# A change to a kernel

A Trainium2 kernel in raw Bass. Each change is traced through the code before it is run; then its result is given, and at the end why.

## The inputs

From the reference program:

~~~python
D_MODEL = 1024
BATCH = 1
SEQ = 1024
DEPTH = 2
N_EVEN = (DEPTH + 1) // 2
N_ODD = DEPTH // 2
DN_ALPHA = (2.0 * DEPTH) ** 0.25
DN_BETA = (8.0 * DEPTH) ** -0.25
RNN_WIDTH = D_MODEL // 2
RNN_HEADS = 8
RNN_HEAD_DIM = RNN_WIDTH // RNN_HEADS
CONV_WIDTH = 4
RG_C = 8.0
MLA_HEADS = 8
MLA_NOPE = 64
MLA_ROPE = 32
MLA_V = 64
MLA_Q_RANK = D_MODEL // 4
MLA_KV_RANK = D_MODEL // 8
MLA_WIDTH = MLA_HEADS * MLA_V
ROPE_THETA = 10000.0
Q_BLOCK = 128
AB_WIDTH = RNN_WIDTH + MLA_WIDTH
AB_IN = RNN_WIDTH + AB_WIDTH + MLA_Q_RANK + MLA_KV_RANK + MLA_ROPE
SSD_INNER = 2 * D_MODEL
SSD_HEAD_DIM = 64
SSD_HEADS = SSD_INNER // SSD_HEAD_DIM
SSD_GROUPS = 4
SSD_STATE = 128
SSD_CHUNK = 128
SSD_CONV_DIM = SSD_INNER + 2 * SSD_GROUPS * SSD_STATE
SSD_IN = SSD_INNER + SSD_CONV_DIM + SSD_HEADS
DEPTH_2 = 1
MIX_WIDTH = D_MODEL
ATTN_WIDTH = MIX_WIDTH // 2
SSM_WIDTH = MIX_WIDTH - ATTN_WIDTH
HEAD_DIM = 64
N_HEADS = ATTN_WIDTH // HEAD_DIM
BLOCK = 128
SSM_GROUP = 16
D_FF = 2816
def setup_inputs(seed=0):
    out = dict(first_inputs(seed))
    for name, value in second_inputs(seed + 1).items():
        if name != "x":
            out[name + "_2"] = value
    return out
def setup_inputs(seed=0):
    import zlib
    import numpy as np
    out = dict(_drawn_inputs(seed))
    spreads = {}
    factors = {'ab_conv_b': 2.693,
     'ab_gate_a_b': 8.0,
     'ab_gate_x_b': 8.0,
     'mla_q_norm': 8.0,
     'mla_kv_norm': 8.0,
     'ssd_conv_b': 4.148,
     'a_re_2': 200.0,
     'b_glu_2': 23.167,
     'ffn2_post_g_2': 3.542,
     'a_im_2': 33.296,
     'log_dt_2': 37.944,
     'b_re_2': 45.32,
     'b_im_2': 46.936,
     'c_re_2': 45.472,
     'c_im_2': 46.256}
    for name, (base, spread) in spreads.items():
        noise = np.random.default_rng([zlib.crc32(name.encode()), seed]).standard_normal(out[name].shape)
        drawn = base * np.exp(spread * noise) if base else spread * noise
        out[name] = __import__('jax').numpy.asarray(drawn.astype(out[name].dtype))
    for name, factor in factors.items():
        out[name] = (out[name] * factor).astype(out[name].dtype)
    return out
~~~

## The kernel

This version passes the check below. Parts that the changes do not touch are left out, as marked.

~~~python
from contextlib import ExitStack
import numpy as np
import concourse.bass as bass
from concourse import mybir
ACT = mybir.ActivationFunctionType
ALU = mybir.AluOpType
AX = mybir.AxisListType
F32 = mybir.dt.float32
F32R = mybir.dt.float32r
BF16 = mybir.dt.bfloat16
I32 = mybir.dt.int32
S = 1024
D = 1024
HALF = 512
# ... lines 15 to 25 left out
NORM_AT = CONST_AT + 7 * 1024
SMALL_AT = NORM_AT - 512
WORK_AT = NORM_AT + 14 * 1024
# ... lines 29 to 31 left out
        self.sem = sem
# ... lines 33 to 54 left out
        for i, (_, signals) in enumerate(self.items):
# ... lines 56 to 72 left out
        self.sem = sem
        self.n = 0
    def dma(self, queue, out, in_, *after):
        self.n += 16
        sem = self.sem
        if out.dtype == F32R:
            out, in_ = out.bitcast(F32), in_.bitcast(F32)
        elif in_.dtype == F32R:
            in_ = in_.bitcast(F32)
        queue(lambda e: e.dma_start(out, in_).then_inc(sem, 16), *after)
        return (self, self.n)
# ... lines 84 to 87 left out
        self.free = []
class Buf:
    def __init__(self, t, pages, free, by_page=()):
        self.by_page = by_page
        self.t = t
        self.pages = pages
        self.free = free
        self.ready = []
    def __getitem__(self, key):
        return self.t[key]
def flat(*tokens):
    out = []
    for t in tokens:
        if t is None:
            continue
        if isinstance(t, list):
            out += flat(*t)
        else:
            out.append(t)
    return out
def op(method):
    return lambda *a, **k: lambda e: method(e, *a, **k)
tt = op(lambda e, *a, **k: e.tensor_tensor(*a, **k))
# ... lines 111 to 146 left out
    at, n = {}, 0
    for name, k in sizes:
        at[name] = (n, k)
# ... lines 150 to 154 left out
        self.hi = hi
        self.lo = lo
        self.ready = ready
class Program:
    def __init__(self, nc, ctx, io, plan, kept):
        self.nc = nc
        self.io = io
# ... lines 162 to 165 left out
        self.PE, self.DV, self.AC, self.PO, self.SP, self.AD = (
            Queue(self.semaphore(n)) for n in ("pe", "dve", "act", "pool", "sp", "actdma"))
        ps = self.keep("ps", lambda: ctx.enter_context(nc.psum_tensor("ps", [128, 4096], F32)))
        self.ps = ps
        self.bank = [Bank(ps[:, 512 * i:512 * (i + 1)], i) for i in range(8)]
# ... lines 171 to 178 left out
        self.raw = [self.at(f"raw{i}", [128, 8, 128], F32, RAW_AT + 4096 * i) for i in range(NRAW)]
# ... lines 180 to 193 left out
    def semaphore(self, name):
        return self.keep("sem_" + name, lambda: self.ctx.enter_context(self.nc.semaphore("s_" + name)))
    def dmasem(self, name):
        if name not in self.dmasems:
            self.dmasems[name] = DmaSem(self.semaphore("d_" + name))
        return self.dmasems[name]
    def at(self, name, shape, dt, offset):
        make = lambda: (self.nc.alloc_sbuf_tensor_at(name, shape, dt, offset=offset), shape, dt, offset)
        got = self.keep(name, make)
        assert got[1:] == (shape, dt, offset), name
        return got[0]
    def take(self, name, shape, dt, kb):
        n = 1
        for s in shape[1:]:
            n *= s
        t = self.at(name, shape, dt, WORK_AT + kb * 1024)
        pages = range(kb, kb - (-n * (2 if dt == BF16 else 4) // 1024))
        assert pages[-1] < WORK_KB, (name, kb)
        free, by_page = [], []
        for p in pages:
            assert self.page[p] is not None, (name, p)
            free += [t for t in self.page[p] if t not in free]
            by_page.append(self.page[p])
            self.page[p] = None
        return Buf(t, pages, free, by_page)
    def give(self, buf, *tokens):
        for p in buf.pages:
            assert self.page[p] is None
            self.page[p] = flat(*tokens)
    def take_small(self, name, shape):
        return self.at(name, shape, F32, SMALL_AT)
    def load(self):
        n = self.loaded
        s = n % NRAW
        name, _ = self.plan[n]
        free = self.split_done[n - NRAW] if n >= NRAW else None
        self.rawsem[s].dma(self.SP, self.raw[s][:, :, :].rearrange("p a b -> p (a b)"), self.io["units"][self.row[name]], free)
        self.loaded += 1
    def split(self, n):
        (s, free), r = self.slots.pop(0), n % NRAW
        name, gain = self.plan[n]
        raw, hi, lo = self.raw[r], self.whi[s], self.wlo[s]
        came = (self.rawsem[r], 16 * (n // NRAW + 1))
        if gain is None:
            ths = []
            for half in (slice(0, 4), slice(4, 8)):
                ths.append(self.AC(act(hi[:, half, :], raw[:, half, :], ACT.Copy), came, free))
            for half, th in zip((slice(0, 4), slice(4, 8)), ths):
                tl = self.DV(tt(lo[:, half, :], raw[:, half, :], hi[:, half, :].bitcast(F32), ALU.subtract), came, free, th)
        elif gain[1] == 1:
            g = self.col(gain[0])
            th = self.AC(act(hi[:, :, :], raw[:, :, :], ACT.Copy, scale=g), came, free, self.cols_ready)
            tl = self.DV(stt(lo[:, :, :], raw[:, :, :], g, hi[:, :, :].bitcast(F32), ALU.mult, ALU.subtract), came, free, th, self.cols_ready)
        elif gain[1] == 2:
            th, tl = [], []
            for k in range(2):
                g = self.col(gain[0] + k)
                half = slice(4 * k, 4 * (k + 1))
                th.append(self.AC(act(hi[:, half, :], raw[:, half, :], ACT.Copy, scale=g), came, free, self.cols_ready))
                tl = self.DV(stt(lo[:, half, :], raw[:, half, :], g, hi[:, half, :].bitcast(F32), ALU.mult, ALU.subtract), came, free, th[k], self.cols_ready)
            th = th[-1]
        else:
            ths = []
            for k in range(8):
                g = self.col(gain[0] + k)
                ths.append(self.AC(act(hi[:, k, :], raw[:, k, :], ACT.Copy, scale=g), came, free, self.cols_ready))
            for k in range(8):
                g = self.col(gain[0] + k)
                tl = self.DV(stt(lo[:, k, :], raw[:, k, :], g, hi[:, k, :].bitcast(F32), ALU.mult, ALU.subtract), came, free, ths[k], self.cols_ready)
            th = ths[-1]
        self.split_done.append([th, tl])
        self.units.append(Unit(hi, lo, [th, tl], s))
# ... lines 266 to 295 left out
    def col(self, c, rows=slice(0, 128)):
# ... lines 297 to 306 left out
    def constants(self):
# ... lines 308 to 332 left out
        self.small_n = 0
        self.small_free = [[], [], [], []]
# ... lines 335 to 340 stand in the diff
        self.rb_free = [[], []]
        self.rb_ready = [[], []]
# ... lines 343 to 345 left out
    def load_constants(self):
        io = self.io
        sem = [self.dmasem(f"const{i}") for i in range(5)]
        self.cols_ready = sem[0].dma(self.SP, self.cols[:, :], io["cols"])
        self.ident_ready = sem[1].dma(self.SP, self.ident[:, :], io["ident"])
        self.sel_ready = sem[2].dma(self.SP, self.sel[:, :], io["sel"])
        self.tri_ready = sem[3].dma(self.SP, self.tri[:, :], io["tri"])
        self.first_mask_ready = sem[4].dma(self.SP, self.first_mask[:, :], io["ssd_mask"])
    def derive_constants(self):
        DV = self.DV
        t1 = DV(copy(self.mask_b[:, :], self.first_mask[:, :]), self.first_mask_ready)
        t2 = DV(copy(self.ident_b[:, :], self.ident[:, :]), self.ident_ready)
# ... lines 358 to 387 left out
    def rstd(self, state, n, eps, bank, out, after_out, tok=None, after_tok=()):
        PE, DV, AC = self.PE, self.DV, self.AC
# ... lines 390 to 399 left out
        b.free = [t]
        t = DV(ts(y.bitcast(I32), v.bitcast(I32), -0.5, 1597463007.0, op0=ALU.mult, op1=ALU.add), t)
        for _ in range(3):
# ... lines 403 to 408 left out
        for _ in range(self.rate):
# ... lines 410 to 416 left out
        b.free = [tc]
        return (tc, ttok) if tok is not None else tc
    def new_x(self, h, k, x, ready, square, bias=None):
        cut = slice(HALF * h, HALF * (h + 1))
        hi, lo = self.XH[:, k, cut], self.XL[:, k, cut]
# ... lines 422 to 435 left out
        cut = slice(HALF * h, HALF * (h + 1))
        self.xsum[h][k] = self.DV(tt(self.XS[:, k, cut], self.XH[:, k, cut].bitcast(F32), self.XL[:, k, cut].bitcast(F32), ALU.add), self.xready[h][k], *after)
    def new_xs(self, h, tile, square):
        out, before = [], None
# ... lines 440 to 463 left out
    def load_x(self, square_wanted, beside):
        io = self.io
        buf = [self.take(f"xin{h}", [128, 8, HALF], F32, [26, 53][h]) for h in range(2)]
        came = []
        for h in range(2):
# ... lines 469 to 472 left out
            for k in range(8):
                x = io["x"][128 * k:128 * (k + 1), HALF * h:HALF * (h + 1)]
                came.append(self.dmasem(f"xin{8 * h + k}").dma(self.SP, buf[h][:, k, :], x, buf[h].free))
        for h in range(2):
# ... lines 477 to 485 left out
            else:
                self.give(buf[h], self.drain(gen))
# ... lines 488 to 504 left out
        for _ in range(n * self.rate):
# ... lines 506 to 510 left out
    def drain_beside(self):
        while self.beside:
            self.tick()
    END = object()
    def layernorm(self, h, v, vready, total, g, b, bank, square, done):
        PE, DV, AC = self.PE, self.DV, self.AC
        rb = self.rb[h]
        ps = bank()
        tp = PE(mm(ps.ap, self.ones[:, :], self.acc[total["acc"]][:, :], start=True, stop=True), ps.free, total["ready"], self.ones_ready)
        self.sum_taken(total, tp)
        tm = AC(act(rb[:, :], ps.ap, ACT.Copy, scale=-1.0 / D), tp, self.rb_free[h])
        ps.free = [tm]
# ... lines 523 to 555 left out
    def post_norm(self, h, y, ready, n, gain, bank, square, done, last=False):
        DV = self.DV
        cut = slice(HALF * h, HALF * (h + 1))
# ... lines 559 to 569 left out
        if last:
            out = []
            for k in range(8):
                a, t2, _ = tile(k)
                out.append(self.dmasem(f"out{h}{k}").dma(self.SP, self.io["out"][128 * k:128 * (k + 1), cut], a, t2))
# ... lines 575 to 588 left out
    def project(self, unit, h, bank, M=128):
        cut = slice(HALF * h, HALF * (h + 1))
# ... lines 591 to 594 left out
    def half_tile(self, unit, h, bank, part, M=128):
        cut = slice(HALF * h, HALF * (h + 1))
# ... lines 597 to 604 left out
    def rope_tables(self, box):
        DV, AC = self.DV, self.AC
        R = slice(64, 128)
        cs = self.cs = self.take("cs", [128, S], F32, 0)
        pos = self.take("pos", [128, S], I32, 17)
        k = self.take("turns", [128, S], F32, 21)
# ... lines 611 to 617 stand in the diff
        t = DV(copy(k[R, :], pos[R, :]), t, k.free)
        yield
# ... lines 620 to 633 left out
        tk = t
# ... lines 635 to 643 left out
        t1 = DV(fill(cs[0:64, :], -float(np.float32(96.0) ** np.float32(-0.5))), cs.free)
        cs.ready = [t, t1]
# ... lines 646 to 650 left out
        DV = self.DV
# ... lines 652 to 662 left out
    def ab_columns(self, box):
        DV, AC = self.DV, self.AC
        d = self.dcols
        c, _ = self.columns["gate_a_b"]
        t = DV(ts(d[:, 0:8], self.cols[:, c:c + 8], 0.5, None, op0=ALU.mult), self.cols_ready)
        self.half_bias = [t]
        c, _ = self.columns["lam"]
        lam = self.cols[:, c:c + 4]
        neg, ex, z, z2, sp = d[:, 8:12], d[:, 12:16], d[:, 16:20], d[:, 20:24], d[:, 24:28]
        t1 = DV(ts(neg, lam, -1.0, None, op0=ALU.mult), self.cols_ready)
        t = DV(tt(ex, lam, neg, ALU.min), t1)
        yield
        t = AC(act(ex, ex, ACT.Exp), t)
        yield
        t = yield from self.log1p(sp, ex, (z, z2), [t])
        yield
        t = DV(stt(sp, neg, 0.0, sp, ALU.max, ALU.add), t)
        t = DV(ts(d[:, 28:32], sp, -4.0, None, op0=ALU.mult), t)
        t = DV(ts(d[:, 32:36], sp, 4.0, None, op0=ALU.mult), t)
        self.decay_ready = [t]
        box.append(True)
# ... lines 684 to 687 left out
    def ab_layer(self, square):
        PE, DV, AC, PO, SP, io = self.PE, self.DV, self.AC, self.PO, self.SP, self.io
# ... lines 690 to 696 stand in the diff
        xr = [Buf(both[:, i], [], both.free) for i in range(2)]
        ckvh, ckvl = self.take("ckvh", [128, S], F32R, 37), self.take("ckvl", [128, S], F32R, 41)
        cq = self.take("cq", [128, 2, S], F32, 45)
        ckv = self.take("ckv", [128, S], F32, 79)
# ... lines 701 to 704 left out
        tkvn, tq, tqn = [[], []], [[None, None], [None, None]], [[], []]
        sq_q = [None, None]
        units = {}
        for h in range(2):
# ... lines 709 to 713 left out
            for n in ("ckv", "cq0", "cq1"):
# ... lines 715 to 723 left out
                else:
                    j = int(n[2])
                    t1 = tq[h][j] = AC(act(cq[:, j, cut], bank.ap, ACT.Copy), tp, cq.free)
                    if j == 0:
                        sq_q[h] = sums()
                    t2 = self.add_square(bank.ap, sq_q[h], tp)
                bank.free = [t1, t2]
# ... lines 731 to 736 stand in the diff
            self.beside.append(self.latent(h, [(cq, 0, cqh, cql), (cq, 1, cqh, cql)], sq_q[h], 256, tq[h], tqn[h]))
        xr_ready = [None] * 4
        xr_ready[0] = self.drain_with(self.rnn_in(0, xr[0], gemm))
        scale = -float(np.float32(96.0) ** np.float32(-0.5))
        kt = [self.take(f"kt{i}", [128, HALF], F32, 67 + 2 * i) for i in range(3)]
        krs = [[self.take(f"krs{h}{i}", [128, HALF], F32R, [[73, 75], [77, 83]][h][i]) for i in range(2)] for h in range(2)]
        unit = self.unit(("ab", "kr"))
        kr_saved = []
        for h in range(2):
# ... lines 746 to 748 left out
            A, B = slice(64, 96), slice(96, 128)
# ... lines 750 to 753 left out
            t3 = DV(tt(s[A, :], a[A, :], b[A, :], ALU.add), t1, t2, s.free)
# ... lines 755 to 759 left out
            for i, (x, t) in enumerate(((hi, t5), (lo, t6))):
                t = self.dmasem(f"krs{h}{i}").dma(SP, io["s_kr"][i, :, cut], x[64:128, :], t)
# ... lines 762 to 775 left out
        self.beside.append(self.rglru(both, xr, xr_ready, gates))
        xr_ready[1] = self.drain_with(self.rnn_in(1, xr[1], gemm))
        tkvn, tqn = [flat(*x) for x in tkvn], [flat(*x) for x in tqn]
# ... lines 779 to 870 stand in the diff
        cut = slice(HALF * h, HALF * (h + 1))
        yield
# ... lines 873 to 876 left out
        for src, j, hi, lo in tiles:
# ... lines 878 to 882 left out
            t3 = self.DV(tt(ll, s, hh.bitcast(F32), ALU.subtract), t2, lo.free)
# ... lines 884 to 907 left out
    def rglru(self, both, xr, xr_ready, unit):
        PE, DV, AC, SP = self.PE, self.DV, self.AC, self.SP
# ... lines 910 to 918 left out
        ysem = [self.dmasem(f"yr{g}") for g in range(2)]
        free = [flat(*[gens[g][n].free for n in ("xc", "xch", "xcl", "ta")]) for g in range(2)]
        cfree = list(free)
        split = {}
# ... lines 923 to 949 left out
        ti = self.take("ti", [128, S], F32, 4)
        tifree = ti.free
        none = iter(())
# ... lines 953 to 958 stand in the diff
            b = gens[i % 2]
            xc, xch, xcl, a, z, ta = (b[n] for n in ("xc", "xch", "xcl", "a", "z", "ta"))
# ... lines 961 to 963 left out
            A, B = d[:, 28 + i:29 + i], d[:, 32 + i:33 + i]
# ... lines 965 to 984 left out
            yield
# ... lines 986 to 996 stand in the diff
                t = DV(stt(xc[:, cut], z[:, cut], 1.0, bank.ap, ALU.add, ALU.mult), t, t_i)
# ... lines 998 to 1009 left out
    def attention(self, ops, passes, table, ybuf, filler, finish, whole):
        PE, DV, AC = self.PE, self.DV, self.AC
        LEAD, LAG = 6, 2
        Pb = self.take(f"{ybuf}P", [128, 36, 128], F32, 45)
        P = [Pb[:, i * (i + 1) // 2:(i + 1) * (i + 2) // 2, :].rearrange("p a b -> p (a b)") for i in range(8)]
# ... lines 1015 to 1026 left out
        ready = {}
        later = []
        groups = [(hd, m, g) for hd in range(8) for m in range(4) for g in range(m + 1)]
        due = {}
        for hd in range(8):
            for i in range(8):
                due.setdefault(10 * hd - LEAD + (i * (i + 1) // 2 * 10) // 36, []).append((hd, i))
        def scores(hd, i):
# ... lines 1035 to 1039 left out
            for c in range(0, nk, 512):
                width = min(512, nk - c)
                dst = self.ps[:, 512 * b0 + c:512 * b0 + c + width]
# ... lines 1043 to 1063 left out
        def turn(k):
            hd, m, g = groups[k]
            bank, s = self.bank[6 + k % 2], k % NPT
            for kb in range(2):
                for w in range(2):
                    i, kt = 2 * m + w, 2 * g + kb
                    src = self.zero[:, :] if kt > i else P[i][:, 128 * kt:128 * (kt + 1)]
                    t = PE(tr(bank.ap[:, 256 * kb + 128 * w:256 * kb + 128 * (w + 1)], src, self.ident[:, :]),
                           bank.free, ready[hd, m], self.ident_ready, self.zero_ready)
            ptile = bank.ap.rearrange("p (a b) -> p a b", a=2)
            if g == m:
                pfree[2 * m] = pfree[2 * m + 1] = [t]
            if plain(k):
                th = AC(act(ptf[s][:, :, :], ptile, ACT.Copy), t, ptfree[s])
                bank.free = [th]
                return [th]
            th = AC(act(pth[s][:, :, :], ptile, ACT.Copy), t, ptfree[s])
            tl = DV(tt(ptl[s][:, :, :], ptile, pth[s][:, :, :].bitcast(F32), ALU.subtract), th, ptfree[s])
            bank.free = [tl]
            return [th, tl]
        def values(k, tok):
            hd, m, g = groups[k]
            o, s = ops(hd), k % NPT
            bank = self.bank[m % 2]
# ... lines 1088 to 1094 stand in the diff
                    continue
                PE(mm(out, v, pth[s][:, kb, :], start=kt == 0, stop=False), *after)
                tp = PE(mm(out, v, ptl[s][:, kb, :], start=False, stop=kt == 2 * m + 1))
# ... lines 1098 to 1104 left out
            t1 = AC(act(ot[:, :], bank.ap[64:128, 0:256], ACT.Copy), tp, otfree[m % 2])
# ... lines 1106 to 1108 left out
            if m % 2 == 1 and hd % 2 == 1:
                yfree[m // 2] = finish(hd // 2, m // 2, yb, t2)
# ... lines 1111 to 1116 stand in the diff
            for x in due.get(k, ()):
                scores(*x)
            if k >= LAG:
                values(k - LAG, token.pop(k - LAG))
# ... lines 1121 to 1132 left out
    def heads(self, places, load, load_v):
        ops = {}
# ... lines 1135 to 1141 stand in the diff
                    come(hd + 2)
# ... lines 1143 to 1185 stand in the diff
        def passes(o, q, k):
            return [(o["qh"][:, q], o["kh"][:, k]), (o["qh"][:, q], o["kl"][:, k]), (o["ql"][:, q], o["kh"][:, k])]
        s = self.take("gate_s", [128, S], F32, 81)
# ... lines 1189 to 1209 left out
        ysem = [self.dmasem(f"ymla{h}") for h in range(2)]
        def finish(pair, h, yb, t):
            cut = slice(HALF * h, HALF * (h + 1))
            t = DV(stt(yb[:, cut], s[:, cut], 0.5, yb[:, cut], ALU.mult, ALU.mult), t, state["s_ready"][h])
            state["s_free"][h] = [t]
# ... lines 1215 to 1222 stand in the diff
        self.give(s, *state["s_free"])
        for b in places.values():
            for n in ("qh", "ql", "kh", "kl"):
                self.give(b["bufs"][n], b["free"])
            self.give(b["bufs"]["v"], b["vfree"])
    def ab_out(self, square):
        PE, DV, AC, SP, io = self.PE, self.DV, self.AC, self.SP, self.io
# ... lines 1230 to 1233 left out
        ready = [[None] * 8 for _ in range(2)]
        for h in range(2):
            for k in range(8):
                t = self.dmasem(f"y{8 * h + k}").dma(SP, y[h][:, k, :], io["s_y"][128 * k:128 * (k + 1), HALF * h:HALF * (h + 1)], self.y_saved[k], y[h].free)
# ... lines 1238 to 1241 left out
    def output(self, names, K, yh, yl, ready, place, ln, square, v_at):
        PE, DV = self.PE, self.DV
# ... lines 1244 to 1247 left out
        for h in range(2):
            if h == 0:
                v, vfree = v0.t, v0.free
            else:
                v, vfree = self.at("v1", [128, 8, HALF], F32, WORK_AT), flat(last)
# ... lines 1253 to 1271 left out
            self.drain_beside()
            buf = v0 if h == 0 else place[0]
# ... lines 1274 to 1278 left out
    def ffn(self, f, square, final, ahead):
        PE, DV, AC = self.PE, self.DV, self.AC
# ... lines 1281 to 1291 left out
        turn = 0
# ... lines 1293 to 1429 left out
        DV = self.DV
        both = lambda v: v.unsqueeze(1).to_broadcast([v.shape[0], 2] + list(v.shape[1:]))
        part = lambda v, i: v[:, i]
        t1 = DV(tt(tmp[0], a, both(b[0]), ALU.mult), *after)
        t2 = DV(tt(tmp[1], a, both(b[1]), ALU.mult), *after)
        t3 = DV(tt(part(out, 0), part(tmp[0], 0), part(tmp[1], 1), ALU.add if conj else ALU.subtract), t1, t2)
# ... lines 1436 to 1438 left out
        DV = self.DV
# ... lines 1440 to 1456 left out
        PE, DV, AC, SP, io = self.PE, self.DV, self.AC, self.SP, self.io
# ... lines 1458 to 1471 left out
        t1 = AC(act(ezr, zr, ACT.Exp), tr_, w)
        t_r8 = AC(act(r8, zr, ACT.Exp, scale=8.0), tr_, w)
        t2 = AC(act(th, zr, ACT.Tanh, scale=0.5), tr_, w)
        t = DV(ts(hz, zi, 0.5, None, op0=ALU.mult), ti, w)
        t3 = self.turns(sh, k, hz, 0.0, t, w)
# ... lines 1477 to 1480 left out
        t3 = AC(act(sh, sh, ACT.Sin), t3)
# ... lines 1482 to 1510 left out
        sem = {n: self.dmasem("s5" + n) for n in ("sl", "p0", "p1", "ca", "k", "ph")}
# ... lines 1512 to 1576 left out
        t1 = DV(copy(w2[:, 0], ur), t_u, wp.free, t_fi)
        t2 = DV(ts(w2[:, 1], ui, -1.0, None, op0=ALU.mult), t_v, t_fi)
# ... lines 1579 to 1610 left out
        PE, DV, AC, SP, io = self.PE, self.DV, self.AC, self.SP, self.io
# ... lines 1612 to 1619 left out
        hi = [self.take(f"mh{i}", [128, HALF], F32R, 20 + 4 * i) for i in range(2)]
        lo = [self.take(f"ml{i}", [128, HALF], F32R, 22 + 4 * i) for i in range(2)]
        sem = [[self.dmasem(f"ms{i}{j}") for j in range(2)] for i in range(2)]
        tfree = [b.free for b in tmp]
        sfree = [flat(hi[i].free, lo[i].free) for i in range(2)]
        saved = []
        count = 0
# ... lines 1627 to 1656 left out
        vh = [self.take(f"mv{i}", [128, 8, 128], F32R, 64 + 4 * i) for i in range(2)]
        vsem = [self.dmasem(f"mv{i}") for i in range(2)]
# ... lines 1659 to 1683 left out
        for _ in range(4):
# ... lines 1685 to 1698 left out
        begun = self.dilated_begin(saved)
# ... lines 1700 to 1703 left out
        PE, DV, AC = self.PE, self.DV, self.AC
        U = self.s5_U = self.take("s5U", [128, 32, 8, 16], F32, 48)
        rc = self.s5_small[:, 26, 0:8]
        bank = self.norm_bank()
# ... lines 1708 to 1712 left out
        bank.free = [t_rc]
# ... lines 1714 to 1727 left out
        for _ in range(4):
            self.done(tp)
        return t_u
    def s5_states(self, t_u):
        PE, DV, AC, SP, io = self.PE, self.DV, self.AC, self.SP, self.io
        U = self.s5_U
        saved = self.s5_saved
# ... lines 1735 to 1738 left out
        P = self.take("s5P", [128, 2, 4, 128], F32, 64)
# ... lines 1740 to 1742 left out
        sem = {n: self.dmasem("s5" + n) for n in ("P", "PH", "CA")}
# ... lines 1744 to 1748 left out
        def load_out(sl, *after):
            r = [sem["CA"].dma(SP, ca[:, :, :, :, :].rearrange("p i q d c -> p (i q d c)"), io["s_ca"][sl], saved, *after)]
            for j in range(8):
                r.append(gsem[j].dma(SP, G[16 * j:16 * (j + 1), :, 16 * j:128], io["s_k5"][:, 8 * sl:8 * sl + 8, 0:128 - 16 * j], t_g0, saved, *after))
# ... lines 1753 to 1766 left out
        Y = self.take("s5Y", [128, 8, 4, 2, 16], F32, 60)
# ... lines 1768 to 1774 left out
        def outputs(sl):
            nonlocal t_o, xfree, yfree
            t_y = []
            for a in range(2):
# ... lines 1779 to 1785 left out
                dst = Y[:, :, :, a, :].rearrange("p i q c -> p q i c")
# ... lines 1787 to 1794 left out
            for i0 in range(0, 8, 4):
# ... lines 1796 to 1798 left out
                dst = yT[:, sl, :].rearrange("p (c i) -> p i c", i=8)[:, i0:i0 + 4, :]
# ... lines 1800 to 1804 left out
        before = iter(())
        for sl in range(4):
# ... lines 1807 to 1816 left out
            A, B, C = (b[:, :, :, :] for b in v)
# ... lines 1818 to 1848 left out
    def s5_out(self, gemm):
        DV, AC, SP, io = self.DV, self.AC, self.SP, self.io
# ... lines 1851 to 1859 left out
        gsem = [self.dmasem(f"s5gt{i}") for i in range(2)]
# ... lines 1861 to 1884 left out
    def dilated_begin(self, saved):
        SP, io = self.SP, self.io
        tsem = [self.dmasem(f"dtab{i}") for i in range(2)]
        places = {}
        def place(g):
            bufs = {n: self.take(f"dil_{n}{g}", [128, S], F32R, 16 * (1 - g) + 4 * i) for i, n in enumerate(("q", "kh", "kl"))}
            bufs["v"] = self.take(f"dil_v{g}", [128, 8, 128], F32R, 16 * (1 - g) + 12)
# ... lines 1892 to 1898 stand in the diff
                                                ("kh", lo, io["s_mk"][0, hd]), ("kh", hi, io["s_mk"][0, hd]),
# ... lines 1900 to 1908 stand in the diff
            come(hd)
            come_v(hd)
        first(0)
        return first, ops, places
    def dilated(self, begun):
        SP, io = self.SP, self.io
        first, ops, places = begun
# ... lines 1916 to 1918 left out
        ysem = [self.dmasem(f"ydil{h}") for h in range(2)]
# ... lines 1920 to 1930 left out
    def mix_out(self, square):
        PE, DV, AC, SP, io = self.PE, self.DV, self.AC, self.SP, self.io
# ... lines 1933 to 1936 left out
        ready = [[None] * 8 for _ in range(2)]
        for h in range(2):
            for k in range(8):
                t = self.dmasem(f"y{8 * h + k}").dma(SP, y[h][:, k, :], io["s_my"][128 * k:128 * (k + 1), HALF * h:HALF * (h + 1)], self.y_saved[k], y[h].free)
# ... lines 1941 to 1945 left out
        for h in range(2):
            v, vfree = (v0.t, v0.free) if h == 0 else (self.at("mixv1", [128, 8, HALF], F32, WORK_AT), flat(last))
# ... lines 1948 to 1963 left out
            self.drain_beside()
            buf = v0 if h == 0 else y[0]
            self.start_beside(h, square, self.post_norm(h, lambda k, v=v: v[:, k, :], vready, sums, self.gain_at["mixpost"], self.norm_bank, square,
                                              lambda out, buf=buf: self.give(buf, out)))
# ... lines 1968 to 1970 left out
    def ssd_layer(self, square, follow):
        PE, DV, AC, PO, SP, io = self.PE, self.DV, self.AC, self.PO, self.SP, self.io
# ... lines 1973 to 1981 left out
        M = [self.take(f"M{i}", [128, HALF], F32, 49 + 2 * i) for i in range(2)]
        prev = self.take("prev", [128, HALF], F32, 53)
        E = self.take("E", [128, HALF], F32, 55)
# ... lines 1985 to 2000 left out
        t_alog = self.dmasem("alog").dma(SP, alog, io["alog"], misc.free)
# ... lines 2002 to 2007 left out
        F = {n: flat(b.free) for n, b in (("B", Bb), ("C0", Cb[0]), ("C1", Cb[1]), ("BT", BT), ("GT", GT), ("xs0", xs[0]), ("xs1", xs[1]),
# ... lines 2009 to 2014 left out
        out_sem = [self.dmasem(f"sto{i}") for i in range(4)]
# ... lines 2016 to 2027 left out
        def end(o):
            o.tp = self.half_tile(o.unit, o.h, o.bank, 1, 32 if o.e == 40 else 128)
            return o
# ... lines 2031 to 2184 left out
        def period(h, g, j, extras, pre=()):
# ... lines 2186 to 2188 left out
            C = Cb[g % 2]
# ... lines 2190 to 2399 left out
        for h in range(2):
            for g in range(4):
                before = (h, g - 1) if g else (h - 1, 3)
                after = (h, g + 1) if g < 3 else (h + 1, 0)
# ... lines 2404 to 2448 left out
    def run(self, stages):
# ... lines 2450 to 2470 left out
        self.drain_beside()
# ... lines 2472 to 2477 left out
    def finish_output(self, written):
        if not written:
            for h in range(2):
                for k in range(8):
# ... lines 2482 to 2484 left out
                    self.dmasem(f"out{h}{k}").dma(self.SP, self.io["out"][128 * k:128 * (k + 1), cut], b[:, :], t)
        self.SP.wait([(s, s.n) for s in self.dmasems.values() if s.n])
STAGES = ["ab", "ssd", "f1", "mix", "f2"]
def network_kernel(nc, units, cols, x, positions, alog, ident, sel, tri, ssd_mask, mask, dmask, s5, s5d, out, stages=STAGES):
    scratch = lambda name, shape, dt: nc.dram_tensor(name, shape, dt, kind="Internal").ap()
# ... lines 2490 to 2498 stand in the diff
        "s_k5": scratch("s_k5", [16, 32, 128], F32),
    }
    with ExitStack() as ctx:
# ... lines 2502 to 2509 left out
        with nc.Block() as block:
            @block.sync
            def _(e):
                p.SP.play(e)
            @block.tensor
            def _(e):
                p.PE.play(e)
            @block.vector
            def _(e):
                p.DV.play(e)
            @block.scalar
            def _(e):
                p.AC.play(e)
            @block.gpsimd
            def _(e):
# ... lines 2525 to 2529 left out
def pack_units(a):
# ... lines 2531 to 2574 left out
    for i in range(4):
        rows = mix[256 * i:256 * (i + 1)].reshape(2, 128, 2048).transpose(1, 0, 2)
# ... lines 2577 to 2645 left out
~~~

## The check

Each version is built for the chip and then run in the instruction-level simulator with its race detector on. The run must end, and the outputs must be finite and agree with the reference within bounds. A version can fail by a data race, a semaphore race, a deadlock, NaN or inf, wrong values, a read of memory that it has not written, or a refusal by the build. The simulator fills memory that was never written with NaN and refuses most reads of bytes that still belong to an earlier tile.

## Change 1, to the kernel above

~~~diff
--- before.py
+++ after.py
@@ -335,6 +335,7 @@
         self.beside = []
         self.rate = 1
         self.held = []
+        self.jobs, self.step = [], 0
         self.reserve = []
         self.settle = 4
         self.x_late, self.rb_late = [False, False], [False, False]
@@ -611,7 +612,8 @@
         ang_ = self.take("angles", [128, S], F32, 4)
         ang, r = ang_.t, cs.t
         t = self.dmasem("pos").dma(self.SP, pos[R, :], self.io["positions"].to_broadcast([64, S]), pos.free)
-        yield
+        for _ in range(5):
+            yield
         ready = self.cols_ready
         c1, c2 = 6.28125, 253.0 / 131072.0
         c3 = 2.0 * np.pi - c1 - c2
@@ -690,7 +692,6 @@
         rope, decay = [], []
         self.beside.append(self.rope_tables(rope))
         self.tick()
-        self.beside.append(self.ab_columns(decay))
         cs = self.cs
         gemm = self.ring(0, 1, 2)
         both = self.take("xr", [128, 2, S + 3], F32, 8)
@@ -731,6 +732,7 @@
                 if h == 1:
                     self.done(tp, units[n])
                 self.tick()
+        self.beside.append(self.ab_columns(decay))
         self.until(rope)
         cqh, cql = self.take("cqh", [128, 2, S], F32R, 17), self.take("cql", [128, 2, S], F32R, 25)
         for h in range(2):
@@ -779,92 +781,84 @@
         begun = self.mla_begin(kr_saved)
         v_saved = begun["v_saved"]
         u = self.unit(("ukv", 0), (self.columns["kv_norm"][0], 1))
-        vh = [self.take(f"vs{i}", [128, 8, 128], F32R, 57 + 4 * i) for i in range(2)]
-        vsem = [self.dmasem(f"vs{i}") for i in range(2)]
+        staging = []
+        def stage(kb):
+            n = len(staging)
+            b = self.take(f"st{n}", [128, HALF], F32, kb)
+            staging.append({"buf": b, "sem": self.dmasem(f"st{n}"), "free": b.free})
+        def send(b, dst, t, saved):
+            t = b["sem"].dma(SP, dst, b["src"], t)
+            b["free"] = [t]
+            saved.append(t)
+        for i in range(4):
+            stage(57 + 2 * i)
+        count = 0
+        def turn():
+            nonlocal count
+            count += 1
+            b = staging[count % len(staging)]
+            b["src"] = b["buf"][:, :]
+            return b
         for i in range(8):
             bank = self.next_bank(gemm)
-            v = vh[i % 2]
-            free = [(vsem[i % 2], vsem[i % 2].n)] if i >= 2 else v.free
             rhs_h = u.hi[:, 4:8, :].rearrange("p a b -> p (a b)")
             rhs_l = u.lo[:, 4:8, :].rearrange("p a b -> p (a b)")
             ch, cl = ckvh[:, 128 * i:128 * (i + 1)], ckvl[:, 128 * i:128 * (i + 1)]
             tp = self.mm3(bank.ap, ch, cl, rhs_h, rhs_l, True, True, bank.free, u.ready, tkvn[i // 4])
-            src = bank.ap.rearrange("p (h c) -> p h c", h=8)
-            t2 = AC(act(v[:, :, 0:64], src, ACT.Copy), tp, free)
-            t3 = DV(tt(v[:, :, 64:128], src, v[:, :, 0:64].bitcast(F32), ALU.subtract), t2, free)
-            bank.free = [t3]
-            dst = io["s_v"].rearrange("h t c -> t h c")[128 * i:128 * (i + 1)]
-            v_saved.append(vsem[i % 2].dma(SP, dst, v[:, :, :], t2, t3))
+            b = turn()
+            t = AC(act(b["src"], bank.ap, ACT.Copy), tp, b["free"])
+            bank.free = [t]
+            b["src"] = b["src"].rearrange("p (h c) -> p h c", h=8)
+            send(b, io["s_v"][:, :, i, :].rearrange("h p c -> p h c"), t, v_saved)
             self.tick(2)
-        for v, s in zip(vh, vsem):
-            self.give(v, (s, s.n))
-        out_ = [[self.take(f"st{g}{j}", [128, HALF], F32R, 57 + 4 * g + 2 * j) for j in range(2)] for g in range(2)]
-        sems = [[self.dmasem(f"st{g}{j}") for j in range(2)] for g in range(2)]
-        ofree = [flat(out_[g][0].free, out_[g][1].free) for g in range(2)]
-        count = 0
-        def store(src, ready, dst, saved):
-            nonlocal count
-            g = count % len(out_)
-            count += 1
-            hi, lo = out_[g]
-            t1 = AC(act(hi[:, :], src, ACT.Copy), ready, ofree[g])
-            def low():
-                t2 = DV(tt(lo[:, :], src, hi[:, :].bitcast(F32), ALU.subtract), t1, ofree[g])
-                ofree[g] = [sems[g][0].dma(SP, dst[0], hi[:, :], t1), sems[g][1].dma(SP, dst[1], lo[:, :], t2)]
-                saved.extend(ofree[g])
-                return [t1, t2]
-            return low
         for j in range(4):
             for h in range(2):
                 bank = self.next_bank(gemm)
                 cut = slice(HALF * h, HALF * (h + 1))
                 tp = self.mm3(bank.ap, u.hi[:, j, :], u.lo[:, j, :], ckvh[:, cut], ckvl[:, cut], True, True, bank.free, u.ready, tkvn[h])
-                bank.free = store(bank.ap, [tp], [io["s_k"][i, 2 * j:2 * j + 2, :, cut].rearrange("a p t -> (a p) t") for i in range(2)], begun["k_saved"][j])()
+                b = turn()
+                t = AC(act(b["src"], bank.ap, ACT.Copy), tp, b["free"])
+                bank.free = [t]
+                send(b, io["s_k"][2 * j:2 * j + 2, :, cut].rearrange("a p t -> (a p) t"), t, begun["k_saved"][j])
                 self.tick(2)
         self.done(tp, u)
         self.give(ckvh, tp)
         self.give(ckvl, tp)
         u0, u1 = self.unit(("uq", 0), (self.columns["q_norm"][0], 1)), self.unit(("uq", 1), (self.columns["q_norm"][0] + 1, 1))
-        qt = [self.take(f"qt{i}", [128, HALF], F32, [65, 83][i]) for i in range(2)]
-        over, late = 0, None
-        for hd in range(8):
+        over = 0
+        for hd in (1, 2, 3, 4, 5, 6, 7, 0):
+            if hd == 0:
+                self.drain_beside()
+                if over < 3:
+                    begun["place"](0)
+                begun["split"]()
             for h in range(2):
                 bank = self.next_bank(gemm)
                 cut = slice(HALF * h, HALF * (h + 1))
                 for j, u in enumerate((u0, u1)):
                     tp = self.mm3(bank.ap, u.hi[:, hd, :], u.lo[:, hd, :], cqh[:, j, cut], cql[:, j, cut], j == 0, j == 1,
                                   bank.free, u.ready, tqn[h])
-                q = qt[h]
-                t1 = DV(tt(q[:, :], bank.ap, cs[:, cut], ALU.mult), tp, cs.ready, q.free)
+                b = turn()
+                t1 = DV(tt(b["src"], bank.ap, cs[:, cut], ALU.mult), tp, cs.ready, b["free"])
                 bank.free = [t1]
-                if late:
-                    late()
-                low = store(q[:, :], [t1], [io["s_q"][hd, j][:, cut] for j in range(2)], begun["q_saved"][hd])
-                def late(q=q, low=low):
-                    q.free = low()
+                if hd == 0:
+                    b["free"] = begun["direct"](h, b["src"], t1)
+                    continue
+                send(b, io["s_q"][hd][:, cut], t1, begun["q_saved"][hd])
                 self.tick(2)
                 over += not self.beside
                 if over == 1:
-                    for g in range(2, 4):
-                        out_.append([self.take(f"st{g}{j}", [128, HALF], F32R, 63 + 4 * g + 2 * j) for j in range(2)])
-                        sems.append([self.dmasem(f"st{g}{j}") for j in range(2)])
-                        ofree.append(flat(out_[g][0].free, out_[g][1].free))
-                if over == 4:
+                    for i in range(4):
+                        stage(71 + 2 * i)
+                if over == 3:
                     begun["place"](0)
-        late()
         self.done(tp, u0)
         self.done(tp, u1)
         self.give(cs, t1)
-        for q in qt:
-            self.give(q, q.free)
         self.give(cqh, tp)
         self.give(cql, tp)
-        for g in range(len(out_)):
-            for j in range(2):
-                self.give(out_[g][j], ofree[g])
-        self.drain_beside()
-        if over < 4:
-            begun["place"](0)
+        for b in staging:
+            self.give(b["buf"], b["free"])
         self.mla(begun)
         self.ab_out(square)
     def latent(self, h, tiles, square, n, ready, box):
@@ -953,6 +947,8 @@
         while xr_ready[0] is None:
             yield
         yield from head(0)
+        yield
+        yield
         tz, tp = gated(0)
         xr_ready[2] = yield from self.rnn_in(2, xr[0], gemm)
         for i in range(4):
@@ -986,11 +982,11 @@
             self.half_tile(g, 1, banks[1], 0)
             yield
             tps.append(self.half_tile(g, 1, banks[1], 1))
+            yield
             if i < 3:
                 tz, tp = gated(i + 1)
                 if i == 2:
                     self.done(tp, unit)
-            yield
             for h, bank in enumerate(banks):
                 cut = slice(HALF * h, HALF * (h + 1))
                 t = AC(act(z[:, cut], bank.ap, ACT.Tanh, scale=0.5), tps[h], t_u)
@@ -1088,7 +1084,7 @@
             out = bank.ap[:, 0:256]
             for kb in range(2):
                 kt = 2 * g + kb
-                v = o["v"][:, kt, :]
+                v = o["v_tile"](kt)
                 after = (bank.free if kt == 0 else None, tok, o["v_ready"])
                 if plain(k):
                     tp = PE(mm(out, v.bitcast(F32), ptf[s][:, kb, :], start=kt == 0, stop=kt == 2 * m + 1), *after)
@@ -1111,6 +1107,9 @@
         plain = lambda k: k % 10 in whole
         token = {}
         for k in range(-LEAD, len(groups)):
+            self.step = k
+            if self.jobs and self.jobs[0][0] <= k:
+                self.jobs.pop(0)[1]()
             if k >= 0:
                 token[k] = turn(k)
             flush()
@@ -1135,7 +1134,7 @@
         def come(hd):
             b = places[hd % 2]
             o = ops[hd] = b["bufs"].copy()
-            o["ready"] = load(hd, b)
+            load(hd, b, o)
             def scored(tp, t):
                 b["free"], b["used"] = flat(tp), flat(t)
                 if hd + 2 < 8:
@@ -1143,43 +1142,83 @@
             def summed(tp):
                 b["vfree"] = flat(tp)
                 if hd + 2 < 8:
-                    ops[hd + 2]["v_ready"] = load_v(hd + 2, b)
+                    load_v(hd + 2, b, ops[hd + 2])
             o["scored"], o["summed"] = scored, summed
         def come_v(hd):
             ops[hd]["v"] = places[hd]["bufs"]["v"]
-            ops[hd]["v_ready"] = load_v(hd, places[hd])
+            load_v(hd, places[hd], ops[hd])
         return come, come_v, lambda hd: ops[hd]
     def mla_begin(self, kr_saved):
-        SP, io = self.SP, self.io
+        DV, AC, SP, io = self.DV, self.AC, self.SP, self.io
         places, q_saved, k_saved, v_saved = {}, [[] for _ in range(8)], [[] for _ in range(4)], []
         pages = [{"qh": 8, "ql": 12, "kh": 4, "kl": 33, "v": 41}, {"qh": 17, "ql": 21, "kh": 25, "kl": 29, "v": 0}]
         begun = {"places": places, "q_saved": q_saved, "k_saved": k_saved, "v_saved": v_saved}
         def place(g):
             bufs = {n: self.take(f"mla_{n}{g}", [128, S], F32R, pages[g][n]) for n in ("qh", "ql", "kh", "kl")}
-            b = places[g] = {"bufs": bufs, "sem": [self.dmasem(f"mla{g}{i}") for i in range(7)]}
-            b["rope"] = [b["sem"][5 + i].dma(SP, bufs[n][64:128, :], io["s_kr"][i], kr_saved, bufs[n].free) for i, n in enumerate(("kh", "kl"))]
+            b = places[g] = {"bufs": bufs, "sem": [self.dmasem(f"mla{g}{i}") for i in range(5)]}
+            b["raw"] = {n: self.at(f"mla_{n}r{g}", shape, F32, WORK_AT + 1024 * (pages[g][p] + kb))
+                        for n, shape, p, kb in (("q", [128, S], "ql", 0), ("k", [128, S], "kl", 0), ("v", [128, 8, 64], "v", 2))}
+            b["rope"] = [b["sem"][3 + i].dma(SP, bufs[n][64:128, :], io["s_kr"][i], kr_saved, bufs[n].free) for i, n in enumerate(("kh", "kl"))]
             b["free"] = flat(*[bufs[n].free for n in ("qh", "ql", "kh", "kl")])
             if g == 0:
                 mask = begun["mask"] = self.take("mla_mask", [128, S], F32, 37)
                 begun["mask_ready"] = self.dmasem("mask").dma(SP, mask[:, :], io["mask"], mask.free)
             come(g)
         def place_v(g):
-            bufs = places[g]["bufs"]
-            bufs["v"] = self.take(f"mla_v{g}", [128, 8, 128], F32R, pages[g]["v"])
-            places[g]["vfree"] = bufs["v"].free
+            b = places[g]
+            b["bufs"]["v"] = self.take(f"mla_v{g}", [128, 2, 8, 64], F32R, pages[g]["v"])
+            b["vfree"] = b["bufs"]["v"].free
             come_v(g)
-        def load(hd, b):
-            r = []
-            for i, n in enumerate(("qh", "ql")):
-                r.append(b["sem"][i].dma(SP, b["bufs"][n][:, :], io["s_q"][hd, i], q_saved[hd], b["free"]))
-            for i, n in enumerate(("kh", "kl")):
-                r.append(b["sem"][2 + i].dma(SP, b["bufs"][n][0:64, :], io["s_k"][i, hd], k_saved[hd // 2], b["free"]))
-            return r + b["rope"]
-        def load_v(hd, b):
-            return [b["sem"][4].dma(SP, b["bufs"]["v"][:, :, :], io["s_v"][hd].rearrange("(a p) c -> p a c", p=128), v_saved, b["vfree"])]
+        def split(raw, hi, lo, after):
+            t = []
+            return (lambda: t.append(AC(act(hi, raw, ACT.Copy), after)),
+                    lambda: t + [DV(tt(lo, raw, hi.bitcast(F32), ALU.subtract), t[0], after)])
+        def load(hd, b, o):
+            bufs, raw, free = b["bufs"], b["raw"], b["free"]
+            rows = slice(0, 64)
+            tk = b["sem"][1].dma(SP, raw["k"][rows, :], io["s_k"][hd], k_saved[hd // 2], free)
+            k1, k2 = split(raw["k"][rows, :], bufs["kh"][rows, :], bufs["kl"][rows, :], flat(tk, free))
+            if hd == 0:
+                o["direct"] = []
+                def both():
+                    k1()
+                    o["ready"] = k2() + b["rope"]
+                begun["split"] = both
+                return
+            tq = b["sem"][0].dma(SP, raw["q"][:, :], io["s_q"][hd], q_saved[hd], free)
+            q1, q2 = split(raw["q"][:, :], bufs["qh"][:, :], bufs["ql"][:, :], flat(tq, free))
+            got = []
+            self.later(4, q1)
+            def between():
+                got.extend(q2())
+                k1()
+            self.later(4, between)
+            def end():
+                o["ready"] = got + k2() + b["rope"]
+            self.later(4, end)
+        def direct(h, q, t):
+            cut = slice(HALF * h, HALF * (h + 1))
+            bufs, o = places[0]["bufs"], ops(0)
+            hi, lo = bufs["qh"][:, cut], bufs["ql"][:, cut]
+            t1, t2 = split(q, hi, lo, flat(t, places[0]["free"]))
+            t1()
+            tokens = t2()
+            o["ready"] = o["ready"] + tokens
+            return tokens
+        def load_v(hd, b, o):
+            v = b["bufs"]["v"]
+            t = b["sem"][2].dma(SP, b["raw"]["v"][:, :, :], io["s_v"][hd], v_saved, b["vfree"])
+            s1, s2 = split(b["raw"]["v"][:, :, :], v[:, 0], v[:, 1], flat(t, b["vfree"]))
+            o["v_tile"] = lambda kt: v[:, :, kt, :]
+            self.later(4, s1)
+            def end():
+                o["v_ready"] = s2()
+            self.later(4, end)
         come, come_v, ops = self.heads(places, load, load_v)
-        begun.update({"place": place, "place_v": place_v, "ops": ops})
+        begun.update({"place": place, "place_v": place_v, "ops": ops, "direct": direct})
         return begun
+    def later(self, steps, job):
+        self.jobs.append((self.step + steps, job))
     def mla(self, begun):
         PE, DV, AC, SP, io = self.PE, self.DV, self.AC, self.SP, self.io
         places, mask, mask_ready, ops = (begun[n] for n in ("places", "mask", "mask_ready", "ops"))
@@ -1215,8 +1254,9 @@
             ty = ysem[h].dma(SP, io["s_y"][512 + 128 * pair:512 + 128 * (pair + 1), cut], yb[:, cut], t)
             self.y_saved[4 + pair] = flat(self.y_saved[4 + pair], ty)
             return [ty]
+        self.step = -8
+        begun["place"](1)
         begun["place_v"](0)
-        begun["place"](1)
         begun["place_v"](1)
         self.attention(ops, passes, lambda hd: (mask, mask_ready), "ymla", filler, finish, (0, 1, 3, 4, 6, 8))
         self.give(mask, places[0]["used"], places[1]["used"])
@@ -1892,7 +1932,7 @@
             bufs["table"] = self.take(f"dtab{g}", [128, S], F32, [81, 36][g])
             places[g] = {"bufs": bufs, "sem": [self.dmasem(f"dil{g}{i}") for i in range(7)],
                          "free": flat(*[bufs[n].free for n in ("q", "kh", "kl")]), "vfree": bufs["v"].free, "used": flat(bufs["table"].free)}
-        def load(hd, b):
+        def load(hd, b, o):
             r = []
             lo, hi = slice(0, 64), slice(64, 128)
             for i, (n, rows, src) in enumerate((("q", lo, io["s_mq"][0, hd]), ("q", hi, io["s_mq"][1, hd]),
@@ -1900,9 +1940,11 @@
                                                 ("kl", lo, io["s_mk"][1, hd]), ("kl", hi, io["s_mk"][1, hd]))):
                 r.append(b["sem"][i].dma(SP, b["bufs"][n][rows, :], src, saved, b["free"]))
             b["table"] = (b["bufs"]["table"], tsem[hd % 2].dma(SP, b["bufs"]["table"][:, :], io["dmask"][hd], b["used"]))
-            return r
-        def load_v(hd, b):
-            return [b["sem"][6].dma(SP, b["bufs"]["v"][:, :, :], io["s_mv"][hd].rearrange("(a p) c -> p a c", p=128), saved, b["vfree"])]
+            o["ready"] = r
+        def load_v(hd, b, o):
+            v = b["bufs"]["v"]
+            o["v_tile"] = lambda kt: v[:, kt, :]
+            o["v_ready"] = [b["sem"][6].dma(SP, b["bufs"]["v"][:, :, :], io["s_mv"][hd].rearrange("(a p) c -> p a c", p=128), saved, b["vfree"])]
         come, come_v, ops = self.heads(places, load, load_v)
         def first(hd):
             place(hd)
@@ -2490,9 +2532,9 @@
     io = {
         "units": units.rearrange("n p c -> n p c"), "cols": cols, "x": x, "positions": positions,
         "ident": ident, "sel": sel, "mask": mask, "alog": alog, "tri": tri, "ssd_mask": ssd_mask, "dmask": dmask, "s5": s5, "s5d": s5d, "out": out,
-        "s_q": scratch("s_q", [8, 2, 128, S], F32), "s_k": scratch("s_k", [2, 8, 64, S], F32),
+        "s_q": scratch("s_q", [8, 128, S], F32), "s_k": scratch("s_k", [8, 64, S], F32),
         "s_state": scratch("s_state", [16, 128, 128], F32),
-        "s_kr": scratch("s_kr", [2, 64, S], F32), "s_v": scratch("s_v", [8, S, 128], F32),
+        "s_kr": scratch("s_kr", [2, 64, S], F32), "s_v": scratch("s_v", [8, 128, 8, 64], F32),
         "s_y": scratch("s_y", [D, S], F32), "s_my": scratch("s_my", [D, S], F32),
         "s_mq": scratch("s_mq", [2, 8, 64, S], F32), "s_mk": scratch("s_mk", [2, 8, 64, S], F32), "s_mv": scratch("s_mv", [8, S, 128], F32),
         "s_ca": scratch("s_ca", [4, 128, 1024], F32), "s_p": scratch("s_p", [4, 128, 1024], F32), "s_ph": scratch("s_ph", [4, 128, 1024], F32),
~~~

### Trace

1. The diff, hunk by hunk.
- `self.jobs, self.step` are new.
- `rope_tables` yields five times after the `pos` DMA.
- `ab_columns` is queued after the ckv/cq loop.
- The store phase uses staging tiles `st0..` at 57, 59, 61, 63 and later 71, 73, 75, 77, with one semaphore each. It stores unsplit k, q and v. Head 0 goes last and directly into its operands.
- `rglru` has two extra yields, and one yield moves ahead of `gated(i + 1)`.
- `values` calls `o["v_tile"](kt)`, and `attention` pops at most one job per step.
- `heads` passes `o` to the loaders.
- `mla_begin` adds aliases `mla_qr`, `mla_kr`, `mla_vr` and performs the split on chip.
- `mla` places slot 1 before the v tiles. The dilated loaders are adapted. DRAM shapes of `s_q`, `s_k`, `s_v` change.

2. `rope_tables`: do the added yields let another tile take pages 17 or 21 early? `self.until(rope)` still stands before `cqh` is taken at 17. `pos`, `turns` and `angles` are all taken before the yields, so the delay changes only when instructions are queued.

3. `ab_columns`: can `rglru` read `d[:, 28 + i...]` before `decay_ready` exists? The generator is queued before the two `latent` ones for `cq` and before `rglru`. The `decay` box is kept, but the line that tests it, if any, is in an omitted span. `drain_with(self.rnn_in(0...))`, the kr section and a second `drain_with` all come after the queueing. The printed lines show no early read; a small uncertainty stays.

4. Staging, V loop. `turn()` makes `count` 1, so the first tile is `staging[1]`; i=3 uses `staging[0]`, and i=4 uses `staging[1]` again. Does the second ACT copy overwrite a tile that the DMA still reads? `send` sets `b["free"] = [t]` with the DMA token, and the next `act(b["src"], ...)` takes `b["free"]`. The next DMA on that semaphore waits on that ACT, so only one is in flight per semaphore. This fits the Trainium skill's rule on DMA semaphores (DMA page: one semaphore per in-flight slot).

5. Shapes. V: the bank `[128, 512]` has columns h*64+c, viewed as `[128, 8, 64]`. The destination `s_v[:, :, i, :]` rearranged to `p h c` is `[128, 8, 64]`. The reload `s_v[hd]` is `[128, 8, 64]`, whose dim 1 is the token block, which agrees with `v_tile(kt)`. K: `s_k[2j:2j+2, :, cut]` is `[128, 512]`, and the reload is `[64, 1024]`. Q: `s_q[hd][:, cut]` is `[128, 512]`, and the reload is `[128, 1024]`. All match.

6. When staging grows from 4 to 8, the index `count % len(staging)` jumps, but each tile carries its own free token. Pages 71 to 78 are those the removed `st2*`, `st3*` took at the same condition, `over == 1`. With seven heads there are 14 turns. `over` runs 1, 2, 3 once `beside` is empty, and `place(0)` fires at 3, or at head 0 if `over < 3`. It fires exactly once in each case: if 3 is reached on the 14th turn, the later test is false.

7. `place(0)` takes qh 8-11, ql 12-15, kh 4-7, kl 33-36 and mask 37-40. `ckvh` (37) was given before the q loop, and `rglru` has ended whenever `over >= 1` or after `drain_beside`. It touches neither `cqh` (17-24) nor `cql` (25-32), still read by head 0.

8. Head 0. `load(0)` starts the k DMA into `mla_kr0` rows 0:64 and sets `begun["split"]`; `split()` is called before the matmuls and sets `o["ready"]`. Then `direct(h, ...)` copies the stage to `qh[:, cut]`, subtracts into `ql[:, cut]`, and appends both tokens to `o["ready"]`. `b["free"]` becomes these tokens, so `give` of the stage is covered. Nothing loads q into slot 0 until head 2.

9. Aliases. `mla_qr` lies on `ql`, `mla_kr` on `kl`, `mla_vr` at v + 2 KiB. The v tile `[128, 2, 8, 64]` is 4096 bytes, and its second half begins at 2048, so raw v is exactly `v[:, 1]`. Can the subtract destroy raw before the ACT copy reads it? `tt(lo, raw, hi)` waits on `t[0]`, that copy. Input and output have identical addresses at every element. The VectorE page's overlap warning concerns partial overlap and single-source two-port modes; `tensor_tensor` has none, so each element is read before its own write.

10. Rope rows: the k DMA and split use rows 0:64 only; `kh` and `kl` rows 64:128 keep the once-loaded rope, which `b["rope"]` orders. Raw q covers all 128 rows of `ql`, and `s_q` holds 128 rows.

11. Job schedule. `self.step = -8`, so jobs due at -4 queue as three for head 1, two for v of head 0, two for v of head 1. `attention` starts at k = -6 and pops at k = -4, -3, -2 (head 1 `ready`), -1, 0 (head 0 `v_ready`), 1, 2 (head 1 `v_ready`). `values(0)` runs at k = 2 and head 0's key was set at 0. `scores(1, 0)` is due at 4. Both keys exist.

12. Middle trip. Head 0's last score is due at 1, so `come(2)` follows near there and its jobs come due about 5; they end about 7, against `scores(2, 0)` at 14. Head 0's last `values` is at k = 11; `load_v(2)` jobs pop at 15 and 16, against `values(20)` at 22. Last: head 5's `values(59)` at 61 gives v jobs at 65, 66, against `values(70)` at 72. The list ends empty, so the dilated attention inherits nothing.

13. Can the reload overwrite what PE still reads? `load` takes `b["free"] = flat(tp)` and `load_v` takes `b["vfree"]`; both engines' splits also take them. All waits name instructions already queued, so no cycle can form.

14. New operand: `v[:, :, kt, :]` is `[128, 2, 64]` with later steps of 512 and 1 elements inside one partition, and 128 stationary columns. Partitions come from dim 0 alone, as the skill's SBUF page requires. The order is hi in 0:64, lo in 64:128, as before. The body of `mm` is omitted. Whether it takes a three-dimensional stationary operand is not printed.

15. `rglru`: the moved yield puts `gated(i + 1)` after it; its ring is omitted. `banks` were already held across yields before their tanh reads, and `gated` still precedes those reads. The allocation order inside the generator is unchanged.

16. Dilated loaders: `o["ready"]`, `o["v_tile"]` and `o["v_ready"]` are set immediately, with the same waits as before.

17. Weighing: the riskiest new access is the in-place split over raw operands, closed by `t[0], after` in the subtract and `b["free"]` on the DMA. Residual risk lies in the three-dimensional stationary operand and the omitted scheduling helpers. The forecast is that the version passes.

Verdict before the run: it passes the check (chance of passing: 80 in 100).

### Result

The version was refused by the build.

~~~text
AssertionError: matmul: the stationary operand (lhsT) lowers to [[1024, 128], [512, 2], [1, 64]], which must be a [K, M] pattern with exactly one free dimension (got 3 dims including the partition dim); slice or rearrange lhsT so its free dims merge (the compiler back end: "RHS AP can only have one free dimension")
  line 2558, in _: p.PE.play(e)
  line 68, in play: ins = what(engine)
  line 109, in <lambda>: return lambda *a, **k: lambda e: method(e, *a, **k)
  line 119, in <lambda>: mm = op(lambda e, *a, **k: e.matmul(*a, **k))
~~~

## Trying a fix

Step 14 left this operand open. The message says that `lhsT` lowers to [[1024, 128], [512, 2], [1, 64]]: 128 partitions, then two free dimensions where one is allowed. The change took `mla_v` as `[128, 2, 8, 64]`, so `v[:, :, kt, :]` joins 64 high columns to 64 low columns lying 8 * 64 = 512 elements away; a step of 64 would be needed to merge them. A repair has to keep both parts of a token block adjacent and keep the on-chip split. `[128, 8, 128]` does so, with high parts in columns 0:64 and low parts in 64:128. Raw v can then arrive in each block's columns 64:128, with its alias starting at the tile's own address. The dilated `v[:, kt, :]` already has one free dimension.

~~~diff
--- before.py
+++ after.py
@@ -1158,5 +1158,5 @@
             b = places[g] = {"bufs": bufs, "sem": [self.dmasem(f"mla{g}{i}") for i in range(5)]}
             b["raw"] = {n: self.at(f"mla_{n}r{g}", shape, F32, WORK_AT + 1024 * (pages[g][p] + kb))
-                        for n, shape, p, kb in (("q", [128, S], "ql", 0), ("k", [128, S], "kl", 0), ("v", [128, 8, 64], "v", 2))}
+                        for n, shape, p, kb in (("q", [128, S], "ql", 0), ("k", [128, S], "kl", 0), ("v", [128, 8, 128], "v", 0))}
             b["rope"] = [b["sem"][3 + i].dma(SP, bufs[n][64:128, :], io["s_kr"][i], kr_saved, bufs[n].free) for i, n in enumerate(("kh", "kl"))]
             b["free"] = flat(*[bufs[n].free for n in ("qh", "ql", "kh", "kl")])
@@ -1167,5 +1167,5 @@
         def place_v(g):
             b = places[g]
-            b["bufs"]["v"] = self.take(f"mla_v{g}", [128, 2, 8, 64], F32R, pages[g]["v"])
+            b["bufs"]["v"] = self.take(f"mla_v{g}", [128, 8, 128], F32R, pages[g]["v"])
             b["vfree"] = b["bufs"]["v"].free
             come_v(g)
@@ -1208,7 +1208,8 @@
         def load_v(hd, b, o):
             v = b["bufs"]["v"]
-            t = b["sem"][2].dma(SP, b["raw"]["v"][:, :, :], io["s_v"][hd], v_saved, b["vfree"])
-            s1, s2 = split(b["raw"]["v"][:, :, :], v[:, 0], v[:, 1], flat(t, b["vfree"]))
-            o["v_tile"] = lambda kt: v[:, :, kt, :]
+            raw = b["raw"]["v"][:, :, 64:128]
+            t = b["sem"][2].dma(SP, raw, io["s_v"][hd], v_saved, b["vfree"])
+            s1, s2 = split(raw, v[:, :, 0:64], v[:, :, 64:128], flat(t, b["vfree"]))
+            o["v_tile"] = lambda kt: v[:, kt, :]
             self.later(4, s1)
             def end():
~~~

`v[:, kt, :]` lowers to one run of 128 elements, so the refusal should go. The tile and its alias both fill 4096 bytes, the same four pages. The DMA now writes eight runs of 64 elements per partition, and the subtract still overwrites exactly the element it reads, after the ACT copy. Waits and job counts stay. The remaining risk is a fault that the build refusal hid, in the job schedule or in left-out helpers; a pass is more likely. Chance of passing: 85 in 100.

The patched version passed the check.

The run confirms that the patched version is built and passes the check; it was not run on a chip. The patch cures the fault for the check and keeps the split on chip. It gives up the single run of 512 raw elements per partition that the v DMA wrote. The try's "has to keep both parts of a token block adjacent" is too strict: `values` could instead issue one matmul per half, at the price of more matmuls; that was not run.

## Why change 1 failed

The deciding rule comes from the message: the stationary operand must be a [K, M] pattern with exactly one free dimension. Before the change the `[128, 8, 128]` tile protected these lines, because `v = o["v"][:, kt, :]` gave the matmul one contiguous run of 128 with the high and low parts side by side.

On a chip. The build refuses this version, so no program exists and nothing reaches a chip.

The trace in hindsight. Step 14 reached the right operand and computed its steps correctly, then left it open: "Whether it takes a three-dimensional stationary operand is not printed". It tested the partition rule, the column count and the order of the halves, which do not settle how many free dimensions are allowed. The printed code gave a hint: stationary operands such as `u.hi[:, j, :]`, `ch`, `self.ones[:, :]` and the old `v[:, kt, :]` each have free dims that merge into one.

Step 17 then ranked the in-place split as the riskiest access and placed the operand among residual risks, although step 9 had closed the split. The patched version still subtracts in place and passes.

Step 12 is not sound where it lets the `load_v(2)` jobs pop at 15 and 16. It leaves out the three jobs that `come(3)` queues after head 1's last score, which is also due at 11 and is issued ahead of `values(9)`. If `scored` runs in that same step, the v jobs pop at 18 and 19, still before `values(20)` at 22; the lines that call `scored` are not printed. The job counts in step 11 hold.

To carry over. When a change re-lays a tile that is sliced as a matmul's stationary operand, write out the slice's [step, count] pairs and check that all free dims merge into one.
